# A change to a kernel

A Trainium2 kernel in Tile. Each change is traced through the code before it is run; then its result is given, and at the end why.

## The inputs

From the reference program:

~~~python
D_MODEL = 1024
BATCH = 1
SEQ = 1024
DEPTH = 1
SSM_D_INNER = D_MODEL
SSM_HEAD_DIM = 64
SSM_HEADS = SSM_D_INNER // SSM_HEAD_DIM
SSM_GROUPS = 4
SSM_D_STATE = 128
SSM_CONV = 4
SSM_CHUNK = 128
SSM_CONV_DIM = SSM_D_INNER + 2 * SSM_GROUPS * SSM_D_STATE
SB_HEAD_DIM = 128
SB_HEADS = 4
SB_QBLK = 128
NSA_HEAD_DIM = 64
NSA_Q_HEADS = 8
NSA_KV_HEADS = 2
CMP_STRIDE = 16
CMP_LEN = 2 * CMP_STRIDE
SEL_BLOCK = 64
N_SEL = 8
WINDOW = 512
NSA_QBLK = 32
D_FF = 11 * D_MODEL // 4
FFN_CONV = 3
NORM_EPS = 1e-6
NEG = -1e30
BIG = 1e30
IN_SPLIT_SIZES = (SSM_D_INNER, SSM_CONV_DIM, SSM_HEADS, 3 * SB_HEADS * SB_HEAD_DIM,
                  NSA_Q_HEADS * NSA_HEAD_DIM, 6 * NSA_KV_HEADS * NSA_HEAD_DIM, 3 * NSA_Q_HEADS, 3 * D_MODEL)
D_IN = sum(IN_SPLIT_SIZES)
kernel_name = "hybrid_ssd_stickbreak_nsa_block"
~~~

The reference program's inputs, by name, type and shape:

~~~text
x: float32 [1, 1024, 1024]
pre_mix_norm: float32 [1, 1024]
w_in: float32 [1, 1024, 9000]
ssm_conv_w: float32 [1, 4, 2048]
ssm_conv_b: float32 [1, 2048]
ssm_dt_bias: float32 [1, 16]
ssm_a_log: float32 [1, 16]
ssm_d: float32 [1, 16]
ssm_norm: float32 [1, 1024]
cmp_pos_k: float32 [1, 32, 64]
cmp_w1_k: float32 [1, 2048, 64]
cmp_w2_k: float32 [1, 64, 64]
cmp_pos_v: float32 [1, 32, 64]
cmp_w1_v: float32 [1, 2048, 64]
cmp_w2_v: float32 [1, 64, 64]
w_br_ssm: float32 [1, 1024, 1024]
w_br_sb: float32 [1, 512, 1024]
w_br_nsa: float32 [1, 512, 1024]
w_out: float32 [1, 1024, 1024]
post_mix_norm: float32 [1, 1024]
pre_ffn_norm: float32 [1, 1024]
ffn_w_up: float32 [1, 1024, 5632]
ffn_conv_w: float32 [1, 3, 5632]
ffn_conv_b: float32 [1, 5632]
ffn_w_down: float32 [1, 2816, 1024]
post_ffn_norm: float32 [1, 1024]
~~~

## The kernel

This version passes the check below. Parts that the changes do not touch are left out, as marked.

~~~python
import itertools
from contextlib import ExitStack, nullcontext
from functools import partial
import numpy as np
import concourse.bass as bass
import concourse.tile as tile
from concourse import mybir
from concourse._compat import with_exitstack
F32 = mybir.dt.float32
R32 = mybir.dt.float32r
BF = mybir.dt.bfloat16
AF = mybir.ActivationFunctionType
OP = mybir.AluOpType
AX = mybir.AxisListType.X
PSUM = bass.MemoryType.PSUM
DRAM = bass.MemoryType.DRAM
T = 1024
# ... lines 18 to 29 left out
def consts():
# ... lines 31 to 62 left out
    bias = b.reshape(2, 4, 8, 128, 64).transpose(0, 2, 3, 1, 4).reshape(16, 128, 256)
# ... lines 64 to 71 left out
    return dict(c_tab=tab, c_aug=aug, c_qa=qa, c_bias=np.ascontiguousarray(bias),
                c_fa=np.ascontiguousarray(fa), c_some=some)
def layout(a):
# ... lines 75 to 84 left out
    x = g.pop("x")[0]
# ... lines 86 to 180 left out
def trunk(ctx: ExitStack, tc: tile.TileContext, A: dict, out: bass.AP, dbg=None):
# ... lines 182 to 212 left out
    def rsqrt_mean(r, v, ps, n):
        pin(act(r, ps, AF.Ln, scale=1.0 / n, bias=eps))
        pin(V.tensor_scalar(v, ps, 1.0 / n, EPS, op0=OP.mult, op1=OP.add))
        pin(act(r, r, AF.Exp, scale=-0.5))
# ... lines 217 to 219 left out
    def sigmoid(dst, src):
        act(dst, src, AF.Exp, scale=-1.0)
        act(dst, dst, AF.Ln, bias=1.0)
        act(dst, dst, AF.Exp, scale=-1.0)
# ... lines 224 to 231 left out
    g_d = scratch("g_d", [24 * 128, T])
# ... lines 233 to 259 left out
        ps = pool.tile([128, 512], F32, name="dense", tag="dense")
# ... lines 261 to 266 left out
    def half_unit(pool, w, rhs, nk, h, out):
        ps = pool.tile([128, 512], F32, name="dense", tag="dense")
        out.append(ps)
        hi, lo = w
        for k in range(nk):
            s = slice(k * 128, (k + 1) * 128)
            for a, b in ((hi, 0), (hi, 1), (lo, 0)):
                mm(ps, a[:, s], rhs(k, h)[b], start=k == 0 and a is hi and b == 0, stop=k == nk - 1 and a is lo)
            yield
    def hs(h):
        return slice(h * 512, (h + 1) * 512)
    def conv(o, h, ps, taps, bias, halo):
        n = len(taps) - 1
        act(o, ps, AF.Identity, bias=bias, scale=taps[0])
# ... lines 281 to 291 left out
    psd = st1.enter_context(tc.tile_pool(name="psd", reuse_waits="tile", bufs=2, space=PSUM))
    psa = st1.enter_context(tc.tile_pool(name="psa", reuse_waits="tile", bufs=1, space=PSUM))
    first_ps = psd.tile([128, 512], F32, name="dense", tag="dense")
    for _ in range(N_START):
        mm(first_ps[:, :128], ones, ones, start=True, stop=True)
    def h_rhs(k, h):
# ... lines 298 to 363 left out
    def column_load(k, h):
        x = x_t(F32)
        xs[h].append(x)
        return nc.sync.dma_start(x, A["xT"][k * 128:(k + 1) * 128, hs(h)])
# ... lines 368 to 387 left out
    stats = [n1p.tile([128, 4], F32, name="stat", bufs=2) for _ in range(2)]
# ... lines 389 to 392 left out
    def first_split():
        for k in range(8):
            if k % 2 == 0:
                chunk_weights(0, k // 2)
            x, hi = xs[0][k], h_hi[:, k, hs(0)]
            pin(act(hi, x, AF.Copy, scale=pre[:, k:k + 1]))
            pin(V.scalar_tensor_tensor(h_lo[:, k, hs(0)], x, pre[:, k:k + 1], fl(hi), op0=OP.mult, op1=OP.subtract))
    def q_units(ci, ws, h, banks, hooks={}):
        pss = [f() for f in banks]
        for k in range(8):
            hi, lo = ws[k // 2]
            for n, ps in enumerate(pss):
# ... lines 405 to 407 left out
                for m, (a, b) in enumerate(((hi, h_hi), (lo, h_hi), (hi, h_lo))):
                    mm(ps, a[:, s], b[:, k, hs(h)], start=k == 0 and m == 0, stop=k == 7 and m == 2)
        return pss
    def q_units_behind(ci, ws, h, banks, back):
        pss = [f() for f in banks]
        for k in range(8 + back):
            for low, at in ((False, k), (True, k - back)):
# ... lines 415 to 417 left out
                for n, ps in enumerate(pss):
                    s = slice((at % 2) * 256 + n * 128, (at % 2) * 256 + (n + 1) * 128)
                    for a, b in ((hi, h_lo),) if low else ((hi, h_hi), (lo, h_hi)):
                        mm(ps, a[:, s], b[:, at, hs(h)], start=k == 0 and a is hi, stop=low and at == 7)
        return pss
    def ps_d():
        return psd.tile([128, 512], F32, name="dense", tag="dense")
# ... lines 425 to 437 left out
    def q_out(q, n, ps):
        pin(act(q[:, n], ps, AF.Copy, scale=0.125))
    def q_store(ci, h, q):
        pin(nc.scalar.dma_start(q_d[ci * 256:(ci + 1) * 256, hs(h)].rearrange("(n p) t -> p n t", p=128), q))
# ... lines 442 to 444 left out
        x = xs[h][k]
        pin(V.scalar_tensor_tensor(x, x, pvc(PV_PRE, k), rows[h], op0=OP.mult, op1=OP.mult))
    def high(h, k):
        highs.append(pin(act(h_hi[:, k, hs(h)], xs[h][k], AF.Copy)))
    def low(h, k):
        lows.append(pin(V.tensor_tensor(h_lo[:, k, hs(h)], xs[h][k], fl(h_hi[:, k, hs(h)]), op=OP.subtract)))
    rows, late = [], []
    def first_rows():
        rows.append(factor_rows(rb, ps_s))
        for k in range(3):
            norm(0, k)
        chunk_weights(1, 3)
        norm(0, 3)
        for t in (6, 7):
            square(t)
        late.append(factor(1))
        norm(0, 4)
        row0 = ev.tile([128, 512], F32, name="o")
        pin(V.tensor_copy(row0, rows[0]))
        rows.append(row0)
    def second_rows():
        rows.insert(1, factor_rows(late[0], ps_s))
    in_order[0] = all_in_order[0] = True
    first_split()
    for p in range(2):
        chunk_weights(1, p)
    first = q_units(0, tm0, 0, (ps_t, ps_t))
    for t in range(4):
        square(t)
    rb = factor(0, [partial(chunk_weights, 1, 2)])
    for t in (4, 5):
        square(t)
    second = q_units(1, tm1, 0, (ps_d, ps_d), {(Q_ROWS, 0): first_rows, (7, 1): second_rows})
    qs = [q_tile("ulo"), q_tile("uhi")]
    for n, ps in enumerate(first):
        q_out(qs[0], n, ps)
    for k in range(8):
        norm(1, k)
        high(1, k)
        if k > 1:
            low(1, k - 2)
        if k > 2:
            high(0, k - 3)
    for n, ps in enumerate(second):
        q_out(qs[1], n, ps)
    for h in range(2):
        for n in range(2):
            pin(P.tensor_tensor(qs[h][:, n], qs[h][:, n], rows[2], op=OP.mult))
        q_store(h, 0, qs[h])
    for k in (6, 7):
        low(1, k)
    for k in range(5, 8):
        norm(0, k)
        high(0, k)
    for k in range(8):
        low(0, k)
    pss = q_units_behind(0, tm0, 1, (ps_o, ps_b), 2)
    qs.append(q_tile("ulo"))
    for n, ps in enumerate(pss):
        q_out(qs[2], n, ps)
    q_store(0, 1, qs[2])
    all_in_order[0] = False
    pss = q_units(1, tm1, 1, (ps_t, ps_t))
    qs.append(q_tile("uhi"))
    for n, ps in enumerate(pss):
        q_out(qs[3], n, ps)
    q_store(1, 1, qs[3])
    n1.close()
    def token_major(ci, ws, evict, banks=(ps_t, ps_s) * 4, together=1, ts=range(8)):
        for t0 in ts[::together]:
            pss = [banks[t]() for t in range(t0, t0 + together)]
            for k in range(8):
                for t, ps in enumerate(pss, t0):
                    tm_products(ps, ci, ws, t, k)
            for t, ps in enumerate(pss, t0):
                evict(t, ps)
    U_CMP, U_SB, U_SSM, U_GATE = 0, 2, 14, 38
    def unit_steps(u, evict, eng=None):
        w = load_w(A["wfm"][u], 1024, eng=eng)
        for h in range(2):
# ... lines 525 to 535 stand in the diff
            self.g = itertools.chain(*gens)
        def take(self, n):
            for _ in itertools.islice(self.g, n):
                pass
        def rest(self):
            for _ in self.g:
                pass
    turn = [1]
    sb_ends = []
    def weights7(wx, src0, src1, n, eng=P, piece=1024):
        def rest(lo, x, hi):
            for c in range(0, x.shape[-1], piece):
                s = slice(c, min(c + piece, x.shape[-1]))
                eng.tensor_tensor(lo[:, s], x[:, s], fl(hi[:, s]), op=OP.subtract)
        raws = []
        for m, src in enumerate((src0, src1)):
            raw = (wx if turn[0] % 3 == 2 else wp).tile([128, 1024], F32, name="wraw", bufs=1 + (turn[0] % 3 < 2))[:, :2 * n]
            turn[0] += 1
            nc.sync.dma_start(raw, src)
            raws.append(raw)
        a11, a12, a21, a22 = [r[:, s] for r in raws for s in (slice(0, n), slice(n, 2 * n))]
        whi, wlo = [wp.tile([128, 1024], R32, name=f"w{x}", bufs=2)[:, :2 * n] for x in ("hi", "lo")]
        ahi, alo = [wx.tile([128, 512], R32, name=f"a{x}", bufs=1)[:, :n] for x in ("hi", "lo")]
        act(whi, raws[0], AF.Copy)
        rest(wlo, raws[0], whi)
        f31, f24 = [wx.tile([128, 1024], F32, name=f"uf{x}", bufs=1)[:, :2 * n] for x in range(2)]
        (h31, l31), (h24, l24) = [[wx.tile([128, 1024], R32, name=f"u{x}")[:, :2 * n] for x in ("hi", "lo")]
                                  for _ in range(2)]
        u3, u1, u2, u4 = [x[:, s] for x in (f31, f24) for s in (slice(0, n), slice(n, 2 * n))]
        eng.tensor_tensor(u1, a21, a22, op=OP.add)
        eng.tensor_tensor(u2, u1, a11, op=OP.add)
        eng.tensor_tensor(u4, u2, a12, op=OP.add)
        act(h24, f24, AF.Copy)
        rest(l24, f24, h24)
        eng.tensor_tensor(u3, a11, a21, op=OP.add)
        act(h31, f31, AF.Copy)
        rest(l31, f31, h31)
        act(ahi, a22, AF.Copy)
        rest(alo, a22, ahi)
        lo, up = slice(0, n), slice(n, 2 * n)
        return {1: (whi[:, lo], wlo[:, lo]), 2: (whi[:, up], wlo[:, up]), 3: (h24[:, up], l24[:, up]),
                4: (ahi, alo), 5: (h31[:, up], l31[:, up]), 6: (h24[:, lo], l24[:, lo]), 7: (h31[:, lo], l31[:, lo])}
    def product(ps, w, rhs, q, first):
        hi, lo = w[q]
        for k, b in enumerate(rhs[q]):
            s = slice(k * 128, (k + 1) * 128)
            for n, (x, y) in enumerate(((hi, b[0]), (hi, b[1]), (lo, b[0]))):
                mm(ps, x[:, s], y, start=first and k == 0 and n == 0, stop=k == len(rhs[q]) - 1 and n == 2,
                   skip_group_check=True)
    def combos(b11, b12, b21, b22, eng):
        eng.tensor_tensor(b22, b12, b22, op=OP.subtract)
        eng.tensor_tensor(b12, b11, b12, op=OP.subtract)
        eng.tensor_tensor(b11, b22, b11, op=OP.subtract)
        eng.tensor_tensor(b21, b11, b21, op=OP.add)
    def gates(j0, j1, steps=unit_steps):
# ... lines 591 to 599 stand in the diff
    with behind(columns_in, highs[-1], lows[-1]):
        Fill(gates(0, START_GATES, partial(unit_steps, eng=V))).rest()
    x_pools.append((early.enter_context(tc.tile_pool(name="xu", side="right", reuse_waits="tile", bufs=1)), X_LAST))
    s_d = scratch("s_d", [24 * 128, T])
    def ssm_units():
        wx = wx0
        rhs = {q: [None] * 4 for q in range(1, 8)}
        with behind(columns_in, highs[-1], lows[-1]):
            first_w = weights7(wx, A["wfm"][U_SSM], A["wfm"][U_SSM + 1], 512, V)
        turn[0] = 2
        for k in range(4):
            b = [xs[h][k + n] for n in (0, 4) for h in range(2)]
            with behind(lows[-1]):
                combos(*b, V)
            for q, n, h in ((1, 0, 0), (2, 4, 0), (3, 4, 1)):
                rhs[q][k] = h_rhs(k + n, h)
            for q, t in zip((6, 5, 4, 7), b):
                rhs[q][k] = t
        for q in (6, 7, 5, 4):
            for k in range(4):
                t, hi, lo = rhs[q][k], x_t(), x_t()
                act(hi, t, AF.Copy)
                lows.append(V.tensor_tensor(lo, t, fl(hi), op=OP.subtract))
                rhs[q][k] = hi, lo
        with behind(columns_in):
            nc.sync.dma_start(tab, A["c_tab"][:, 128:])
        tc.keep_in_program_order(V.tensor_copy(rtab, tab[:, C_TS:C_TS + 256]))
        ends = ps_b()
        def snap(ps):
            t = x_t(F32)
            act(t, ps, AF.Copy)
            return t
        for q, m in [(q, m) for q in range(4) for m in ((0, 2, 1) if q < 3 else (0, 1, 2))]:
            u0 = 6 * q + 2 * m
            halos = [ends[:, 4 * n:4 * n + 4] for n in ((2, 3) if m else (0, 1))]
            def evict(n, h, ps):
                o = ev.tile([128, 512], F32, name="o")
                if m < 2:
                    cu = q * 4 + 2 * m + n
                    conv(o, h, ps, [pvc(PV_CW, 4 * cu + 3 - d) for d in range(4)], pvc(PV_CB, cu), halos[n])
                act(o, o if m < 2 else ps, AF.Silu)
                nc.sync.dma_start(s_d[(u0 + n) * 128:(u0 + n + 1) * 128, hs(h)], o)
            with behind(columns_in, highs[-1], lows[-1]) if q == 0 else nullcontext():
                w = weights7(wx, A["wfm"][U_SSM + u0], A["wfm"][U_SSM + u0 + 1], 512,
                             *((V,) if u0 == 4 else (P, 256))) if u0 else first_w
            x, y, z, v = ps_d(), ps_s(), ps_t(), ps_o()
            product(x, w, rhs, 1, True)
            s1 = snap(x)
            product(y, w, rhs, 2, True)
            V.tensor_tensor(y, y, s1, op=OP.add)
            evict(0, 0, y)
            product(x, w, rhs, 6, False)
            s2 = snap(x)
            product(z, w, rhs, 7, True)
            product(x, w, rhs, 5, False)
            s3 = snap(x)
            product(v, w, rhs, 4, True)
            V.tensor_tensor(s2, z, s2, op=OP.subtract)
            V.tensor_tensor(v, v, s2, op=OP.add)
            evict(1, 0, v)
            V.tensor_tensor(z, z, s3, op=OP.subtract)
            evict(1, 1, z)
            product(x, w, rhs, 3, False)
            evict(0, 1, x)
    ssm_units()
    tc.keep_in_program_order(nc.scalar.preload_act_table_set(TABLE))
    early.close()
    both = ExitStack()
    keep = both.enter_context(tc.tile_pool(name="keep", side="right", reuse_waits="tile", bufs=1))
    dte = keep.tile([128, 2, 8, 16], F32, name="dte")
    dta = keep.tile([128, 8, 16], F32, name="dta")
    acu = keep.tile([128, 8, 16], F32, name="acu")
    eac = keep.tile([128, 8, 16], F32, name="eac")
    eend = keep.tile([128, 8, 16], F32, name="eend")
    ac_d = dram.tile([3, 8, 16, 128], BF, name="ac_d", tag="ac_d")
    sel = keep.tile([128, 8], BF, name="sel")
    V.tensor_tensor(sel, ident[:, 0:8], ident[:, 8:16], op=OP.add)
    V.tensor_tensor(sel, sel, ident[:, 16:24], op=OP.add)
    ident_b = keep.tile([128, 128], BF, name="ident_b")
    V.tensor_copy(ident_b, ident)
# ... lines 680 to 685 left out
    def ssm_rows(q, ns, row=row_t, halves=(0, 1)):
        for h, n in itertools.product(halves, ns):
# ... lines 688 to 690 left out
            nc.sync.dma_start(r[h], s_d[(6 * q + n) * 128:(6 * q + n + 1) * 128, hs(h)])
    ssm = [{} for _ in range(4)]
# ... lines 693 to 712 left out
def nsa_stage(nc, tc, es, env):
# ... lines 714 to 745 left out
    wk = early.enter_context(tc.tile_pool(name="nsa_w", side="right", reuse_waits="tile", bufs=1))
# ... lines 747 to 759 left out
    for g, h, n in itertools.product(range(2), range(2), range(2)):
        r, c = slice((2 * g + n) * 128, (2 * g + n + 1) * 128), E.hs(h)
# ... lines 762 to 767 left out
    for s in range(2):
# ... lines 769 to 779 left out
        for _ in E.unit_steps(E.U_CMP + s, evict):
# ... lines 781 to 786 left out
        E.sigmoid(e[:127], ph[:127, :64])
# ... lines 788 to 824 left out
    pks = [(ps_t(), ps_s()) for _ in range(2)]
    for k in range(8):
        hi, lo = tm2[k // 2]
        for h, a in itertools.product(range(2), range(2)):
            s = slice((k % 2) * 256 + a * 128, (k % 2) * 256 + (a + 1) * 128)
            for m, (x, y) in enumerate(((hi, E.h_hi), (lo, E.h_hi), (hi, E.h_lo))):
                mm(pks[h][a], x[:, s], y[:, k, E.hs(h)], start=k == 0 and m == 0, stop=k == 7 and m == 2)
    for h in range(2):
        for a, p in enumerate(pks[h]):
# ... lines 834 to 836 left out
            for n, x in enumerate((hi, lo)):
                nc.sync.dma_start(k_d[a][n, :, E.hs(h)], fl(x))
# ... lines 839 to 844 left out
    E.sigmoid(sg, dtr[:, :, 16:40])
# ... lines 846 to 856 left out
    act(da, da, AF.Exp, scale=-1.0)
    act(da, da, AF.Ln, bias=1.0)
    V.scalar_tensor_tensor(E.dte[:, 0], dz, 0.0, da, op0=OP.max, op1=OP.add)
    ea = wk.tile([128, 16], F32, name="ea")
    act(ea, hv[:, 1, :], AF.Exp)
# ... lines 862 to 865 left out
    wk = es.enter_context(tc.tile_pool(name="nsa_q", reuse_waits="tile", bufs=2))
    def compressed(g, i):
# ... lines 868 to 877 left out
        if g and i < 4:
            act(Q1[64:80, :], fl(Q1[64:80, :]), AF.Copy, scale=0.0)
        ps = ps_b()[:, :256]
        for a in range(2):
            mm(ps[:, a * 128:(a + 1) * 128], qT[:, a, :], KC[g], start=True, stop=True)
        bias = wk.tile([128, 256], F32, name="cbias")
        nc.sync.dma_start(bias, A["c_bias"][g * 8 + i])
        p = wk.tile([128, 4, 64], F32, name="cp")
        pf = p.rearrange("p h n -> p (h n)")
        V.tensor_tensor(ps, ps, bias, op=OP.add)
# ... lines 888 to 891 left out
        act(ps, ps, AF.Exp)
# ... lines 893 to 913 left out
        for _ in range(CMP_LAG):
            yield
# ... lines 916 to 920 left out
        yield
        yield
# ... lines 923 to 928 left out
        yield
        yield
# ... lines 931 to 936 left out
    def maxima(g, i):
# ... lines 938 to 941 left out
        for h in range(4):
            for a in range(2):
# ... lines 944 to 946 left out
                for n, (c0, c1) in enumerate(parts):
# ... lines 948 to 957 left out
                    yield
# ... lines 959 to 966 left out
        for _ in range(MM_LAG):
            yield
# ... lines 969 to 972 left out
    def attend():
        run = []
        def score(g, i, a, kb):
            Q1, Q2, _ = res[g, i]
# ... lines 977 to 981 left out
            act(w.rearrange("p h q -> p (h q)"), pz, AF.Exp)
# ... lines 983 to 1029 left out
        while True:
            b = yield
# ... lines 1032 to 1036 left out
            b = yield
            if len(wait) > NSA_LAG:
                b = wait.pop(0)
                if b:
                    value(*b)
    def decays():
        df = E.dta.rearrange("p c h -> p (c h)")
        ps = ps_s()
# ... lines 1045 to 1048 left out
        act(E.eac.rearrange(fc), ps[:, :128], AF.Exp)
        act(E.eend.rearrange(fc), ps[:, 128:256], AF.Exp)
        te = E.dte[:, 1].rearrange(fc)
        act(te, ps[:, 256:384], AF.Exp)
        V.tensor_tensor(te, te, E.dte[:, 0].rearrange(fc), op=OP.mult)
        yield
        ps = ps_s()
        tr(ps[:, 384:512], E.acu.rearrange(fc), ident)
        ac = wk.tile([128, 128], F32, name="ac", bufs=1)
        act(ac, ps[:, 384:512], AF.Copy, scale=-1.0)
# ... lines 1059 to 1088 left out
    for n in range(-2, 17):
# ... lines 1090 to 1114 left out
        while n < 15 and (sa.done < min(n + 3, 16) or sb.done < n + 2):
# ... lines 1116 to 1122 left out
def sb_stage(nc, tc, es, env):
# ... lines 1124 to 1128 left out
    def project(h, res):
        res.extend([row_t(R32) for _ in range(2)] for _ in range(6))
        q_hi, q_lo, k_hi, k_lo, v_hi, v_lo = res
        def ev_q(c, ps):
            act(q_hi[c], ps, AF.Copy, scale=SB_SCALE)
# ... lines 1134 to 1141 left out
        def ev_v(c, ps):
# ... lines 1143 to 1147 left out
            pt = E.psd.tile([128, 512], F32, name="dense", tag="dense")
# ... lines 1149 to 1153 left out
        for n, ev in enumerate((ev_q, ev_k, ev_v)):
            yield from E.fine_steps(E.U_SB + 3 * h + n, ev)
    def chain(h, c, ps_z, ps_out, q_hi, q_lo, k_hi, k_lo, v_hi, v_lo):
# ... lines 1157 to 1164 left out
        def strict(x, kb):
            j, c0, _ = cols(kb)
# ... lines 1167 to 1169 left out
        def score(kb):
            _, c0, ks = cols(kb)
# ... lines 1172 to 1178 left out
            act(a[:, c0:], a[:, c0:], AF.Exp)
            act(a[:, c0:], a[:, c0:], AF.Ln, bias=1.0)
# ... lines 1181 to 1185 left out
        def carry(kb):
            _, c0, _ = cols(kb)
            pz, a, _ = st[kb]
# ... lines 1189 to 1201 left out
        def value(kb):
            _, c0, ks = cols(kb)
            pz, _, z = st[kb]
            V.tensor_tensor(z[:, c0:], z[:, c0:], pz[:, c0:], op=OP.add)
            act(z[:, c0:], z[:, c0:], AF.Exp)
# ... lines 1207 to 1211 left out
            if (h, c, kb) == (3, 1, 0):
                E.sb_ends.extend(ends)
# ... lines 1214 to 1220 left out
        for n in range(top + 3):
            for f, m in ((carry, n - 1), (value, n - 2), (score, n)):
                if 0 <= m <= top:
                    f(top - m)
                    yield
# ... lines 1226 to 1231 left out
    def attend(h, fill, late, *qkv):
        gens = [chain(h, 1, ps_s, ps_o, *qkv), chain(h, 0, ps_t, ps_b, *qkv)]
        n = m = i = 0
        while gens:
# ... lines 1236 to 1251 left out
    st = [[] for _ in range(4)]
# ... lines 1253 to 1264 left out
def ssd_stage(nc, tc, es, env):
# ... lines 1266 to 1269 left out
    wk = es.enter_context(tc.tile_pool(name="ssd_w", reuse_waits="tile", bufs=2))
# ... lines 1271 to 1278 left out
    def scan(q, x0, x1, B, C):
# ... lines 1280 to 1282 left out
        hs = slice(4 * q, 4 * q + 4)
        ac = acs[q]
        def front(c):
# ... lines 1286 to 1289 left out
            for n in range(4):
                act(dec[:, n], pseg[:, n * 128:(n + 1) * 128], AF.Relu,
                    bias=E.acu[:, c, 4 * q + n:4 * q + n + 1])
            df = dec.rearrange("p h t -> p (h t)")
            act_marks.append(act(df, df, AF.Exp, scale=-1.0))
            ce = None
            if c > 0:
                ce = ce_t() if c > 1 else first_ce
                act(ce.rearrange("p h t -> p (h t)"), pseg, AF.Exp, scale=-1.0)
# ... lines 1299 to 1311 left out
            V.tensor_tensor(xd, pt[:, None, :256].rearrange("p a (h d) -> p a h d", h=4).to_broadcast([128, 2, 4, 64]),
                            E.dte[:, :, c, hs, None].to_broadcast([128, 2, 4, 64]), op=OP.mult)
            dve_marks.append(V.tensor_tensor(dec, dec, near[:, None, :].to_broadcast([128, 4, 128]), op=OP.mult))
            return c, h, cs, xd, dec, ce, Bc
        def back(c, h, cs, xd, W, ce, Bc):
# ... lines 1317 to 1325 left out
            if c < 7:
# ... lines 1327 to 1331 left out
                else:
                    P.tensor_tensor(state, state, E.eend[:, c, hs, None].to_broadcast([128, 4, 64]), op=OP.mult)
# ... lines 1334 to 1354 left out
        def out(h, zs):
# ... lines 1356 to 1359 left out
            for n, z in enumerate(zs):
                V.scalar_tensor_tensor(z, xs[n][h], pvc(PV_SSM, 2 * q + n), ps, op0=OP.mult, op1=OP.mult)
                hi, lo = [(E.third_t if q % 2 else E.row_t)(R32) for _ in range(2)]
# ... lines 1363 to 1367 left out
        yield
        for c in range(8):
            new = front(c + 1) if c < 7 else None
            yield
# ... lines 1372 to 1374 left out
            yield
# ... lines 1376 to 1381 left out
        while later:
            yield
# ... lines 1384 to 1389 left out
    def fetch(k0, h):
        out = []
        for k in range(4):
            hi, lo = [yb[h].tile([128, 512], R32, name="y", bufs=8) for n in range(2)]
            loaded.append(nc.sync.dma_start(fl(lo), E.y_d[(k0 + k) * 128:(k0 + k + 1) * 128, E.hs(h)]))
# ... lines 1395 to 1401 left out
    def sb_rows(h):
        out = []
        for k in range(4):
            hi, lo = [yb[h].tile([128, 512], R32, name="y", bufs=8) for n in range(2)]
            for t, d, k0 in ((hi, E.y_d, 8), (lo, E.yl_d, 0)):
                loaded.append(nc.sync.dma_start(fl(t), d[(k0 + k) * 128:(k0 + k + 1) * 128, E.hs(h)]))
# ... lines 1408 to 1412 left out
    def two_units(br, j0):
        raw = E.wp.tile([128, 1024], F32, name="wraw", bufs=2)
        hi, lo = [E.wp.tile([128, 1024], R32, name=f"w{n}", bufs=2) for n in ("hi", "lo")]
        for m in range(2):
            nc.sync.dma_start(raw[:, E.hs(m)], A["wb_nsa" if br == 2 else "wb_sb"][j0 + m])
# ... lines 1418 to 1423 left out
    def branches(ys):
# ... lines 1425 to 1429 left out
        def gate_rows():
            if order:
                br, j, h = order.pop(0)
                e = E.row_t()
                es.append((e, nc.sync.dma_start(e, E.g_d[(br * 8 + j) * 128:(br * 8 + j + 1) * 128, E.hs(h)])))
        for _ in range(2):
            gate_rows()
        yield
        ws = {0: two_units(*pairs[0])}
        for n, h in parts:
# ... lines 1440 to 1442 left out
            for m in range(2):
                j = j0 + m
                gate_rows()
                e = es.pop(0)[0]
                out = []
                yield from E.half_unit(Bank(), [x[:, E.hs(m)] for x in ws[n]], lambda k, _: ys[br, h][k], 4, h, out)
# ... lines 1449 to 1456 left out
        def evict(j):
            gate_rows()
            e = es.pop(0)[0]
# ... lines 1460 to 1462 left out
        gens, outs = [], [[] for _ in range(4)]
        for j, k in enumerate((6, 4)):
            w = ws[8] if j == 0 else E.load_w(A["wb_ssm"][j], 1024)
            gens.append(E.half_unit(Bank(), w, lambda k, h: E.ys[k, h], 8, 0, outs[j]))
            yield from itertools.islice(gens[j], k)
        for j, g in enumerate(gens):
            yield from g
            evict(j)
        for j in range(2, 4):
            w = E.load_w(A["wb_ssm"][j], 1024)
            yield from E.half_unit(E.psd, w, lambda k, h: E.ys[k, h], 8, 0, outs[j])
# ... lines 1474 to 1489 left out
    while n == 0 or any(gens):
# ... lines 1491 to 1522 left out
def tail_stage(nc, tc, es, env):
# ... lines 1524 to 1531 left out
    hs = E.hs
# ... lines 1533 to 1535 left out
    psd = es.enter_context(tc.tile_pool(name="psd2", reuse_waits="tile", bufs=6, space=PSUM))
# ... lines 1537 to 1539 left out
    for j, h in order:
        if h == 0 and j in E.begun:
            e = E.part[h, j]
        else:
            e = bt.tile([128, 512], F32, name="ge")
            nc.sync.dma_start(e, E.g_d[j * 128:(j + 1) * 128, hs(h)])
            if j not in E.weights:
                E.weights[j] = load_w(A["wb_ssm"][j], 1024)
            ps, = fm_unit(psd, E.weights[j], lambda k, h: E.ys[k, h], 8, halves=(h,))
# ... lines 1549 to 1563 left out
    for h in range(2):
        o = [x_t(F32) for _ in range(8)]
# ... lines 1566 to 1580 left out
        def factor(ps, ss):
            V.tensor_scalar(ss, ps, 1.0 / DM, EPS, op0=OP.mult, op1=OP.add)
            act(ps, ps, AF.Ln, scale=1.0 / DM, bias=E.eps)
            act(ps, ps, AF.Exp, scale=-0.5)
# ... lines 1585 to 1589 left out
        for j in range(8) if h == 0 else (6, 7, *range(6)):
            if h == 0 or j < 6:
                w_o[j] = load_w(A["wo"][j], 1024)
            ps, = fm_unit(psd, w_o[j], lambda k, _: mix[h, k], 8, halves=(h,))
# ... lines 1594 to 1600 left out
        for j in range(8):
            x = ow.tile([128, 512], F32, name="ox", bufs=8)
            nc.sync.dma_start(x, A["xT"][j * 128:(j + 1) * 128, hs(h)])
# ... lines 1604 to 1613 left out
            nc.sync.dma_start(E.x1_d[j * 128:(j + 1) * 128, hs(h)], o[j])
# ... lines 1615 to 1631 left out
    def bank():
        return psd.tile([128, 512], F32, name="dense", tag="dense")
# ... lines 1634 to 1655 left out
    def gated(f, h, st):
        m = st[0, h]
        gate_marks.append(V.tensor_tensor(m, st["gelu", h], st[1, h], op=OP.mult))
        if not in_pairs(f):
            nc.sync.dma_start(m_d[f * 128:(f + 1) * 128, hs(h)], m)
# ... lines 1661 to 1669 left out
        if f % 2 and h:
            later.extend(combine(p, even[0], even[1], st[0, 0], m))
    later = []
    def combine(p, b11, b12, b21, b22):
        t7, t6, t4 = [up_.tile([128, 512], F32, name="snap", bufs=SNAPS) for _ in range(3)]
# ... lines 1675 to 1685 left out
    def deferred():
        if later:
            later.pop(0)()
    def up_half(f, h, st):
        for s in range(2):
# ... lines 1691 to 1693 left out
            if h == 1 and f == N_FIRST - 1:
                ps = E.lows_last(psd, w_up[u], lambda k, h: h2[h, k], 8, h)
            else:
                ps, = fm_unit(psd, w_up[u], lambda k, h: h2[h, k], 8, halves=(h,))
            conv(u, h, ps, st)
        gated(f, h, st)
    def early7(src0, src1):
        a11, a12, a21, a22 = [up_.tile([128, 512], F32, name="snap", bufs=SNAPS) for _ in range(4)]
        for t, src, h in ((a21, src1, 0), (a22, src1, 1), (a11, src0, 0), (a12, src0, 1)):
            nc.sync.dma_start(t, src[:, hs(h)])
        ahi, alo = [wx.tile([128, 512], R32, name=f"a{x}", bufs=1) for x in ("hi", "lo")]
        f31, f24 = [wx.tile([128, 1024], F32, name=f"uf{x}", bufs=1) for x in range(2)]
        (h31, l31), (h24, l24) = [[wx.tile([128, 1024], R32, name=f"u{x}") for x in ("hi", "lo")] for _ in range(2)]
        u3, u1, u2, u4 = [x[:, hs(h)] for x in (f31, f24) for h in range(2)]
# ... lines 1708 to 1717 left out
        def rest():
            whi, wlo = [E.wp.tile([128, 1024], R32, name=f"w{x}", bufs=2) for x in ("hi", "lo")]
            for h, a in enumerate((a11, a12)):
                act(whi[:, hs(h)], a, AF.Copy)
                P.tensor_tensor(wlo[:, hs(h)], a, fl(whi[:, hs(h)]), op=OP.subtract)
            return {1: (whi[:, hs(0)], wlo[:, hs(0)]), 2: (whi[:, hs(1)], wlo[:, hs(1)]),
                    3: (h24[:, hs(1)], l24[:, hs(1)]), 4: (ahi, alo), 5: (h31[:, hs(1)], l31[:, hs(1)]),
                    6: (h24[:, hs(0)], l24[:, hs(0)]), 7: (h31[:, hs(0)], l31[:, hs(0)])}
# ... lines 1726 to 1755 left out
    first, w_up = [{} for _ in range(N_FIRST)], {}
# ... lines 1757 to 1795 left out
    def m_split(f, h):
        return split_in(m_d[f * 128:(f + 1) * 128, hs(h)])
# ... lines 1798 to 1809 left out
    def down7(c, sets, w0=None):
# ... lines 1811 to 1818 left out
        end = None
        for d in range(2):
            w = weights(c, d) if d or c else w0
            x, y, z = [[bank(), bank()] for _ in range(3)]
            for q, ps, start, h, m, op in ((1, x, True, 0, 0, OP.add), (2, y, True, 0, 0, OP.add),
# ... lines 1824 to 1826 left out
                for n in range(2):
                    product2(ps[n], q, n, start)
                    a = acc[h][4 * d + 2 * n + m]
                    end = V.tensor_tensor(a, a, ps[n], op=op)
        return end
    def m_chunk(f0, nf):
        return {(f, h): m_split(f, h) for h in range(2) for f in range(f0, f0 + nf)}
    def down_first(f0, nf, ms):
        n = nf * 128
        for j in range(8):
# ... lines 1837 to 1841 left out
            pss = fm_unit(psd, (hi, lo), lambda k, h: ms[f0 + k, h], nf)
# ... lines 1843 to 1852 left out
    while later:
# ... lines 1854 to 1858 left out
    for c in range(len(DOWN7)):
        if c:
            sets = m_sets(c)
        end = down7(c, sets, w7)
        if c == 2:
            late = end
    last = len(DOWN) - 1
    f0, nf = DOWN[last]
    ms = [[None, None] for _ in range(nf)]
# ... lines 1868 to 1881 left out
    with tc.issue_after(late.ins):
        for h in range(2):
            nc.sync.dma_start(x1s[h], E.x1_d[:, hs(h)].rearrange("(a p) t -> p a t", p=128))
    ended = None
    def norm_rows(ss, W):
        n = W // 128
        ps, r = [psn.tile([128, 512], F32, name="psn", tag="psn") for _ in range(2)]
# ... lines 1889 to 1911 left out
        ps = bank()
# ... lines 1913 to 1916 left out
    def finish(ss):
# ... lines 1918 to 1924 left out
        for b, c in corners[-1:] + corners[:-1]:
            x, p = x1t[b, c], at[b, c]
            if (b, c) == corners[-1]:
                y = up_.tile([128, 512], F32, name="snap", bufs=SNAPS)
                act(y, p, AF.Copy, scale=rt[:, b:b + 1])
# ... lines 1930 to 1933 left out
    for s0, s1 in LAST:
# ... lines 1935 to 1947 left out
        for j in range(8):
# ... lines 1949 to 1967 left out
            act(a, a, AF.Copy, scale=pvc(PV_PF, j))
# ... lines 1969 to 1976 left out
def kernel(**inputs):
    import concourse.bacc as bacc
    from concourse.bass_utils import run_bass_kernel_spmd
# ... lines 1980 to 1991 left out
~~~

## The check

Each version is built for the chip and then run in the instruction-level simulator with its race detector on. The run must end, and the outputs must be finite and agree with the reference within bounds. A version can fail by a data race, a semaphore race, a deadlock, NaN or inf, wrong values, a read of memory that it has not written, or a refusal by the build. The simulator fills memory that was never written with NaN and refuses most reads of bytes that still belong to an earlier tile. Tile gives a tile its slot at its first write; tiles of one tag take their slots in the order in which the code first writes them, while other ready work may be reordered; a deadlock over slots is found when the kernel is built.

## Change 1, to the kernel above

~~~diff
--- before.py
+++ after.py
@@ -525,11 +525,15 @@
             ps, = fm_unit(psd, w, h_rhs, 8, halves=(h,))
             evict(h, ps)
             yield
+    put_off = []
     def fine_steps(u, evict):
         w = load_w(A["wfm"][u], 1024)
         for h in range(2):
             out = []
-            yield from half_unit(psd, w, h_rhs, 8, h, out)
+            for _ in half_unit(psd, w, h_rhs, 8, h, out):
+                yield
+                if put_off:
+                    put_off.pop(0)()
             evict(h, out[0])
     class Fill:
         def __init__(self, *gens):
@@ -591,9 +595,14 @@
         for j in range(j0, j1):
             def evict(h, ps):
                 e = gp.tile([128, 512], F32, name="gate_e")
-                sigmoid(e, ps)
-                nc.sync.dma_start(g_d[j * 128:(j + 1) * 128, hs(h)], e)
+                def end():
+                    act(e, e, AF.Exp, scale=-1.0)
+                    nc.sync.dma_start(g_d[j * 128:(j + 1) * 128, hs(h)], e)
+                act(e, ps, AF.Exp, scale=-1.0)
+                put_off.extend((partial(act, e, e, AF.Ln, bias=1.0), end))
             yield from steps(U_GATE + j, evict)
+        while put_off:
+            put_off.pop(0)()
     start.close()
     in_order[0] = False
     gp = hx.enter_context(tc.tile_pool(name="gp", reuse_waits="tile", bufs=2))
~~~

### Trace

1. The hunks, in order.
 - Hunk 1: adds a Python list `put_off`, and rewrites `fine_steps` so that after each `yield` of `half_unit` one pending callable is popped and called. It touches PSUM tag `dense` (pool `psd`, `bufs=2`) through `half_unit`, unchanged.
 - Hunk 2: in `gates`, `evict` now issues only `act(e, ps, Exp)`. It queues a `Ln` partial and a closure `end` (final `Exp`, then the store to `g_d[j * 128:(j + 1) * 128, hs(h)]`). Leftovers are flushed after the `for j` loop. It touches tag `gate_e` of pool `gp` (`bufs=2`) and DRAM scratch `g_d` (24*128 rows by 1024).

2. The arithmetic chain. Removed: `sigmoid(e, ps)`, printed as Exp(scale -1), Ln(bias 1), Exp(scale -1). The new pieces are Exp of `ps`, then Ln of `e`, then Exp of `e` with scale -1. They are the same three activations, queued in the order Ln, `end`. `pop(0)` is first in, first out. All are ScalarE activations on SBUF/PSUM float32, and each one depends on the previous through tile `e`, which Tile orders. The values are equal to the old sigmoid.

3. Name binding. Which `e`, `h` and `j` does each queued callable use?
 - `partial(act, e, e, ...)` binds the tile when it is queued.
 - `end` reads `e` and `h` from the frame of that `evict` call. Each call has its own frame, so those two are right.
 - `j` belongs to the generator frame of `gates`: `for j in range(j0, j1):`. It is one shared cell, read when `end` runs and not when it is queued. The old store ran inside `evict`, before `j` could move. So the address now depends on when `end` is called.

4. The start call: `Fill(gates(0, START_GATES, partial(unit_steps, eng=V))).rest()`. The printed end of `unit_steps` is `evict(h, ps)` then `yield`, with no pop. Every pop in the diff is in `fine_steps` or in the flush of `gates`.
 - Trip j=0: evict(0), evict(1), so 4 entries are queued.
 - Trip j=1: 8 entries.
 - After the last trip: 4 * START_GATES entries, and `j` is START_GATES - 1.
 - The flush then runs every `end` with that `j`. All h=0 stores go to `g_d` row block START_GATES - 1, columns 0:512. All h=1 stores go to the same block, columns 512:1024.
 - Row blocks 0 to START_GATES - 2 receive no store. The block that is written ends with the right gate, since WAW tracking keeps its stores in order.
 - The value of START_GATES is in a line left out. With 1 this call is harmless; with 2 or more, block 0 stays unwritten.

5. Does the accumulation deadlock on the two `gate_e` slots? With START_GATES of 2 or more, the third tile's first write (Exp of unit 1, h=0) needs the slot of tile 1 or of tile 2, whose last accesses are the Ln, Exp and store traced later. Ln of tile 1 depends only on the Exp of tile 1. The stated rule orders first writes of one tag, and lets other ready work move ahead. `in_order[0] = False` was set before this code, and none of these calls is wrapped in `pin`. Ln, Exp and store of tile 1 can therefore be scheduled while tile 3 waits, and then release the slot. PSUM `dense` tiles wait for the first Exp of their unit, which joins the same chain and closes no cycle. On the printed lines there is no certain deadlock, though the lookahead is long.

6. The fine path: calls of `gates` with the default or with `fine_steps` for the remaining gates stand in lines left out. A call with `fine_steps` over several units can be run by hand from the diff.
 - Unit j, h=0: 8 yields of `half_unit`, then evict(0) queues Ln and `end`. In h=1, after the first yield Ln is popped, after the second `end`. `j` is unchanged, so the address is right.
 - Unit j, h=1: evict(1) queues Ln and `end`. `fine_steps` then returns without a yield, the `for` moves to j+1, `load_w` runs, and the first yield comes in unit j+1. The pops happen there, with cell `j` = j+1.
 - So the h=1 gate of unit j is stored to block j+1, columns 512:1024. The h=1 gate of unit j+1 goes to block j+2, and so on.
 - Last unit: the flush runs with j1-1, so the last block gets its own value over the earlier misplaced one.
 - Result: block j0, columns 512:1024, is never written, and each middle block holds its predecessor's gate.
 Another consumer of `fine_steps` (the `project` units) may pop these entries first, but the `gates` frame is by then suspended at j+1, so this does not help. Only calls of a single unit each would be correct.

7. Are the missing rows read? In `tail_stage`: `nc.sync.dma_start(e, E.g_d[j * 128:(j + 1) * 128, hs(h)])` over `for j, h in order`, skipped only where `h == 0 and j in E.begun`. With `ps` made from `wb_ssm[j]`, these are branch-0 blocks, the ones that the start call produces first. Branch blocks 8 to 23 are read in `gate_rows` by `E.g_d[(br * 8 + j) * 128:...]`. The h=1 half of block 0 has no skip. The contents of `order` are left out, but every output column half needs its gate. No printed line initialises `g_d` beyond `scratch("g_d", [24 * 128, T])`.

8. What such a read delivers: never-written memory is filled with NaN, so the DMA takes bytes that no instruction has stored. Misplaced but finite gates in the middle blocks would also give wrong values, but they would show only in the final comparison.

9. Other places. `put_off` is defined before both users run. The `Fill` chain is not altered. Deferred activations read SBUF `e` and not `ps`, so the PSUM bank is freed earlier than before and no bank conflict is added. The DRAM stores are Tile-tracked, so no race is added.

10. Weighing. The late-bound `j` misdirects stores in every `gates` call that covers two or more units. With 24 gate blocks and a call named for a range, at least one such call is very likely. The first effect to be met is a load of `g_d` rows that were never stored; NaN propagation and wrong finite gates follow from the same cause. A slot deadlock is possible but not supported by the stated scheduling. The forecast is a failure by a read of unwritten memory.

Verdict before the run: it reads memory that it has not written, or goes out of bounds (chance of passing: 5 in 100).

### Result

The version produced NaN or inf.

~~~text
NonfiniteError: g_d_77 has 65536 nan elements, 100%
~~~

## Trying a fix

Steps 3, 6 and 7 found this fault. The name g_d_77 points to scratch `g_d`; 65536 is 128 x 512, one half-row gate block, and 100% fits a block that no store reached. Binding `j` at definition gives each `end` its own address.

~~~diff
--- before.py
+++ after.py
@@ -594,5 +594,5 @@
     def gates(j0, j1, steps=unit_steps):
         for j in range(j0, j1):
-            def evict(h, ps):
+            def evict(h, ps, j=j):
                 e = gp.tile([128, 512], F32, name="gate_e")
                 def end():
~~~

Both printed callers pass two arguments, so the default keeps each unit's `j`, and every deferred store gets its old address. The failing version already got past the build with the same `gate_e` tiles and queue. Correct addresses add the true waits of gate loads on late stores. A load traced before its deferred store, or a slot cycle through those waits, is the remaining risk, and a small one because the generator flushes at its end. Chance of passing: 88 in 100.

The patched version passed the check.

The run confirms that binding `j` removes the failure; the patched version was not run on a chip. The patch cures the fault, adds no order of its own and gives up nothing of the change: `Ln`, the last `Exp` and the store stay deferred. It does not show which call of `gates` left the NaN block. No other printed line queues a closure over a loop variable in this way.

## Why change 1 failed

The deciding rule is Python's late binding, and it comes from the code: a closure reads a variable of an enclosing frame when it is called, while a default argument is evaluated when the function is defined. Before the change the store stood in `evict` itself, which ran before the generator could advance, so the shared `j` did no harm.

The NaN fill is the simulator's way of showing it. A chip would be harmed too (not run): the unwritten rows would hold old bytes and, in a call of several units with `fine_steps`, columns 512:1024 of the middle blocks would hold the wrong gates.

The trace in hindsight. The cause was reached: step 3 decided it, and steps 4 and 6 followed it to unwritten rows. The counts 4 and 8 entries, and the pops after the first and second yields, recount correctly.

Step 9 is false where it says "the PSUM bank is freed earlier than before". In the removed `sigmoid(e, ps)` only the first `act` read `ps`; the other two read `dst`, so the last read of the bank is the same.

Step 10 called it "a failure by a read of unwritten memory"; the message reports the NaN that step 8 foresaw.

Step 7 rested on the left-out `order`, and step 4 on the left-out START_GATES. The patched version keeps the same deferral and passes, which settles step 5: no slot deadlock.

To carry over. When work in a loop is moved into a closure that is called later, check each loop variable it uses: one that the loop advances before the call must be bound before it advances, for example by a default argument, a `partial` or the frame of a call of its own, or a store can go to another unit's rows.
